# A change to a kernel

A Trainium2 kernel in raw Bass. Each change is traced through the code before it is run; then its result is given, and at the end why.

## The inputs

From the reference program:

~~~python
D_MODEL = 1024
BATCH = 1
SEQ = 256
DEPTH = 2
HEAD_DIM = 64
HEADS_PER_GROUP = 4
ATTN_GROUPS = ((128, 1), (512, 4), (2048, 16))
N_GROUPS = len(ATTN_GROUPS)
ATTN_HEADS = HEADS_PER_GROUP * N_GROUPS
QKV_W = ATTN_HEADS * HEAD_DIM
ATTN_OUT_W = HEADS_PER_GROUP * HEAD_DIM
CONV_W = D_MODEL
CONV_K = 31
D_FF = 2816
ROPE_THETA = 10000.0
EPS = 1e-6
N_BRANCH = 2
N_IN = 3 * QKV_W + 2 * CONV_W + N_BRANCH * D_MODEL
SPLITS = (QKV_W, 2 * QKV_W, 3 * QKV_W, 3 * QKV_W + 2 * CONV_W)
N_MOD = 9
NEG_INF = -1e30
kernel_name = "hybrid_dilated_attn_conformer_conv_macaron"
_drawn_inputs = setup_inputs
def setup_inputs(seed: int = 0) -> dict:
    key = jax.random.key(seed)
    ks = jax.random.split(key, 20)
    f32 = jnp.float32
    nrm = lambda k, shape, scale: (jax.random.normal(k, shape, f32) * scale)
    return {
        "x": nrm(ks[0], (BATCH, SEQ, D_MODEL), 1.0),
        "c": nrm(ks[1], (BATCH, D_MODEL), 1.0),
        "ada_w": nrm(ks[2], (DEPTH, D_MODEL, N_MOD * D_MODEL), 0.5 * D_MODEL ** -0.5),
        "ada_b": nrm(ks[3], (DEPTH, N_MOD * D_MODEL), 0.02),
        "norm_g": 1.0 + nrm(ks[4], (DEPTH, 3, D_MODEL), 0.02),
        "ffn_wg": nrm(ks[5], (DEPTH, 2, D_MODEL, D_FF), D_MODEL ** -0.5),
        "ffn_wu": nrm(ks[6], (DEPTH, 2, D_MODEL, D_FF), D_MODEL ** -0.5),
        "ffn_wd": nrm(ks[7], (DEPTH, 2, D_FF, D_MODEL), D_FF ** -0.5),
        "w_in": nrm(ks[8], (DEPTH, D_MODEL, N_IN), D_MODEL ** -0.5),
        "attn_wo": nrm(ks[9], (DEPTH, ATTN_OUT_W, D_MODEL), ATTN_OUT_W ** -0.5),
        "conv_w": nrm(ks[10], (DEPTH, CONV_K, CONV_W), CONV_K ** -0.5),
        "conv_b": nrm(ks[11], (DEPTH, CONV_W), 0.02),
        "conv_ln_g": 1.0 + nrm(ks[12], (DEPTH, CONV_W), 0.02),
        "conv_ln_b": nrm(ks[13], (DEPTH, CONV_W), 0.02),
        "conv_wo": nrm(ks[14], (DEPTH, CONV_W, D_MODEL), CONV_W ** -0.5),
        "w_out": nrm(ks[15], (DEPTH, D_MODEL, D_MODEL), D_MODEL ** -0.5),
        "final_g": 1.0 + nrm(ks[16], (D_MODEL,), 0.02),
    }
def setup_inputs(seed=0):
    import zlib
    import numpy as np
    out = dict(_drawn_inputs(seed))
    spreads = {}
    factors = {'ada_b': 2.75,
     'norm_g': 7.876,
     'conv_b': 29.986,
     'conv_ln_g': 57.306,
     'conv_ln_b': 51.159,
     'final_g': 8.21}
    for name, (base, spread) in spreads.items():
        noise = np.random.default_rng([zlib.crc32(name.encode()), seed]).standard_normal(out[name].shape)
        drawn = base * np.exp(spread * noise) if base else spread * noise
        out[name] = __import__('jax').numpy.asarray(drawn.astype(out[name].dtype))
    for name, factor in factors.items():
        out[name] = (out[name] * factor).astype(out[name].dtype)
    return out
~~~

## The kernel

This version passes the check below. Parts that the changes do not touch are left out, as marked.

~~~python
import itertools
from contextlib import ExitStack
import concourse.bass as bass
from concourse import mybir
ALU = mybir.AluOpType
ACT = mybir.ActivationFunctionType
AX = mybir.AxisListType
F32 = mybir.dt.float32
F32R = mybir.dt.float32r
BF16 = mybir.dt.bfloat16
P = 128
D = 1024
T = 256
DEPTH = 2
KC = D // P
TT = T // P
FF = 2816
NJ = FF // 256
HD = 64
HPG = 4
NG = 3
# ... lines 22 to 26 left out
GROUPS = 3 * DEPTH
NORMS = GROUPS + 1
PW = 2048
FFN_PANELS = 3 * NJ
M_U, M_QK, M_V0, M_V1, M_G, M_AO, M_G3, M_CO, M_WO = 0, 8, 14, 16, 17, 23, 24, 26, 30
MIX_PANELS = 34
LAYER_PANELS = 2 * FFN_PANELS + MIX_PANELS
PANELS = DEPTH * LAYER_PANELS
# ... lines 35 to 41 stand in the diff
    return p < FIRST_WHOLE or p % LAYER_PANELS - FFN_PANELS in WHOLE
SPLIT_PANELS = [p for p in range(PANELS) if not is_whole(p)]
def splits(p):
    return sum(q < p for q in SPLIT_PANELS)
def ffn_base(f):
    return (f // 2) * LAYER_PANELS + (f % 2) * (FFN_PANELS + MIX_PANELS)
def mix_base(l):
    return l * LAYER_PANELS + FFN_PANELS
# ... lines 50 to 67 stand in the diff
            n = ADA_AT[f + 1] - ADA_AT[f]
            return ADA_AT[f] + min(n, -(-n * i // 24))
    return ADA_AT[0]
C_ADAB, C_NG, C_CW = 0, 9 * KC, 12 * KC
C_CB = C_CW + TAPS * KC
C_LG, C_LB = C_CB + KC, C_CB + 2 * KC
C_LAYER = C_CB + 3 * KC
NPAR = DEPTH * C_LAYER
def decoder_program(nc, x_in, c_row, g_row, params, rope, ident, mask, ada_w, weights, out):
    with ExitStack() as ctx:
        base = (nc.sbuf_base + 31) // 32 * 32
        top = [base]
        def at(offset, name, shape, dt=F32):
            return nc.alloc_sbuf_tensor_at(name, shape, dt, offset=offset)
# ... lines 82 to 92 left out
        def sem(name):
            return ctx.enter_context(nc.semaphore(name))
        raw_at = room(RAW * PW * 4)
        raw = at(raw_at, "raw", [P, RAW, PW])
# ... lines 97 to 99 left out
        hF = sb("hF", [P, KC, T])
        hA_at = room(2 * KC * T * 4, 0)
        hA_hi = at(hA_at, "hA_hi", [P, KC, T], F32R)
        hA_lo = at(hA_at + KC * T * 4, "hA_lo", [P, KC, T], F32R)
        c_bc = sb("c_bc", [P, D])
        gate_bc = sb("gate_bc", [P, D])
        par = sb("par", [P, NPAR])
        mods = sb("mods", [P, GROUPS, 3 * KC])
        modb = sb("modb", [P, GROUPS, 2 * KC])
        gs = sb("gs", [P, GROUPS, KC])
        gcol = sb("gcol", [P, GROUPS, KC])
        mask_all = sb("mask_all", [P, TT * NG * T + P], BF16)
        mask_sb = mask_all[:, 0:TT * NG * T].rearrange("p (q g t) -> p q g t", q=TT, g=NG)
        rope_sb = sb("rope_sb", [P, 2, TT, HD])
        ident_sb = sb("ident_sb", [P, P])
# ... lines 115 to 117 left out
        ssq = sb("ssq", [P, TT])
        std = sb("std", [P, TT])
        rstd = sb("rstd", [P, TT])
# ... lines 121 to 142 left out
        xn_h = at(att_at + 8192, "xn_h", [P, TT, D])
# ... lines 144 to 151 left out
        mid_hi = at(gates_at + 4096, "mid_hi", [P, 2, T], F32R)
        mid_lo = at(gates_at + 6144, "mid_lo", [P, 2, T], F32R)
        end_hi = at(gates_at + 8192, "end_hi", [P, 2, P], F32R)
        end_lo = at(gates_at + 9216, "end_lo", [P, 2, P], F32R)
        product = at(gates_at + 8192, "product", [P, 2, D])
# ... lines 157 to 162 stand in the diff
        ps = ctx.enter_context(nc.psum_tensor("ps", [P, 8, 512], F32))
        S1 = ps[:, 0:2, :].rearrange("p b n -> p (b n)")[:, 0:NG * T].rearrange("p (g t) -> p g t", g=NG)
        S0 = ps[:, 2, 0:NG * P].rearrange("p (g t) -> p g t", g=NG)
        T1 = ps[:, 0:2, :].rearrange("p b n -> p (b n)")[:, 0:6 * P].rearrange("p (g k t) -> p g k t", g=NG, k=TT)
        T0 = S0
# ... lines 168 to 174 stand in the diff
        setup_done, c_ready = sem("setup_done"), sem("c_ready")
        hi_done, lo_done, panel_done = sem("hi_done"), sem("lo_done"), sem("panel_done")
        ada_step, bias_done, mods_done, gcol_done = sem("ada_step"), sem("bias_done"), sem("mods_done"), sem("gcol_done")
        xm_done, x_done, first_done = sem("xm_done"), sem("x_done"), sem("first_done")
        ssq_done, std_done, rstd_done, xn_done = sem("ssq_done"), sem("std_done"), sem("rstd_done"), sem("xn_done")
        hT_done, hf0_done, hf1_done = sem("hT_done"), sem("hf0_done"), sem("hf1_done")
        h_hi_done, h_lo_done = sem("h_hi_done"), sem("h_lo_done")
        half_done, silu_done, mid_done, turn_done = sem("half_done"), sem("silu_done"), sem("mid_done"), sem("turn_done")
        mid_hi_done, mid_lo_done = sem("mid_hi_done"), sem("mid_lo_done")
        sig_done, glu_done, uT_done, cin_done = sem("sig_done"), sem("glu_done"), sem("uT_done"), sem("cin_done")
        rope_mul, rope_done, qT_done, qk_done = sem("rope_mul"), sem("rope_done"), sem("qT_done"), sem("qk_done")
# ... lines 186 to 188 left out
        score_done, max_done, exp_done = sem("score_done"), sem("max_done"), sem("exp_done")
        rden_done, pT_done, probT_done = sem("rden_done"), sem("pT_done"), sem("probT_done")
        pv_done, o_done, oT_done = sem("pv_done"), sem("o_done"), sem("oT_done")
        o_hi_done, o_lo_done = sem("o_hi_done"), sem("o_lo_done")
        ao_done, ya_done = sem("ao_done"), sem("ya_done")
        bn_done, mv_done, ln_std, ln_rstd, ln_xn_done = (
            sem("bn_done"), sem("mv_done"), sem("ln_std"), sem("ln_rstd"), sem("ln_xn_done"))
        bT_done, ln_silu, ln_hi, ln_lo = sem("bT_done"), sem("ln_silu"), sem("ln_hi"), sem("ln_lo")
        co_done, yc_done, y_done, yT_done = sem("co_done"), sem("yc_done"), sem("y_done"), sem("yT_done")
        y_hi_done, y_lo_done = sem("y_hi_done"), sem("y_lo_done")
        final_done = sem("final_done")
# ... lines 200 to 210 stand in the diff
            return xn_q if n in (2, 5) else xn_h
        block = ctx.enter_context(nc.Block())
        @block.sync
        def _(sp):
            def load(p):
                if p >= RAW:
                    sp.wait_ge(panel_done, p - RAW + 1)
                sp.dma_start(raw[:, p % RAW, :], weights[p]).then_inc(raw_in[p % RAW], 16)
            sp.dma_start(c_bc[:], c_row.broadcast_to([P, D])).then_inc(c_in, 16)
            asked = 0
            def load_ada(last):
                nonlocal asked
                for q in range(asked, last):
                    if q >= ADA_RING:
# ... lines 225 to 244 stand in the diff
                    load_ada(min(ada_before(p - 4) + ADA_RING, ADA_AT[1] if p < mix_base(0) else len(ADA)))
            sp.wait_ge(ada_step, len(ADA))
            sp.dma_start(c_bc[:], g_row.broadcast_to([P, D])).then_inc(final_in, 16)
            for tt in range(TT):
                for half in range(2):
                    sp.wait_ge(final_done, 2 * tt + half + 1)
                    c = slice(half * 512, half * 512 + 512)
                    sp.dma_start(out[:, tt, c], xn_h[:, tt, c]).then_inc(out_done, 16)
            sp.wait_ge(out_done, 16 * 4)
# ... lines 254 to 257 left out
        def _(pe):
            hA, hB = (hA_hi, hA_lo), (hB_hi, hB_lo)
            def three(out_ap, stat, mov, start, stop):
                nc.tensor.matmul(out_ap, stat[0], mov[0], start=start, stop=False)
                nc.tensor.matmul(out_ap, stat[0], mov[1], start=False, stop=False)
                return nc.tensor.matmul(out_ap, stat[1], mov[0], start=False, stop=stop)
            def parts(p):
                return w_hi[:, splits(p) % HI, :], w_lo[:, p % RAW, :]
            def ready(p):
                if is_whole(p):
                    pe.wait_ge(raw_in[p % RAW], 16 * (p // RAW + 1))
                else:
                    pe.wait_ge(lo_done, splits(p) + 1)
            def k_half(p, h, tt, b, out_ap, last=None):
                t = slice(tt * P, (tt + 1) * P)
                for i in range(4):
                    k, c = 4 * b + i, slice(512 * i, 512 * i + 512)
                    if is_whole(p):
                        mm = nc.tensor.matmul(out_ap, hF[:, k, t], raw[:, p % RAW, c], start=(k == 0), stop=(k == KC - 1))
                    else:
                        hi, lo = parts(p)
                        mm = three(out_ap, (h[0][:, k, t], h[1][:, k, t]), (hi[:, c], lo[:, c]), k == 0, k == KC - 1)
                if tt == 1:
                    mm.then_inc(panel_done, 1)
                elif last is not None:
                    mm.then_inc(last, 1)
# ... lines 284 to 287 left out
            def two_chunks(p, mids, tt, halves, start, stop, last=None):
                hi, lo = parts(p)
                for half in halves:
                    for kk in range(2):
                        c = slice(kk * D + half * 512, kk * D + half * 512 + 512)
                        mm = three(acc(half, tt), (mids[0][:, kk, :], mids[1][:, kk, :]), (hi[:, c], lo[:, c]),
                                   start and kk == 0, stop and kk == 1)
                if tt == 1 and 1 in halves:
                    mm.then_inc(panel_done, 1)
                elif last is not None and 1 in halves:
# ... lines 298 to 304 stand in the diff
                                                 xn_of(n)[:, tt, k * P:(k + 1) * P], ident_sb[:])
                    mm.then_inc(hT_done, 1)
            def h_ready(n, tt, b):
                pe.wait_ge(h_lo_done, h_at(n, tt, b))
            def gu(j):
                return 4 + 2 * (j % 2)
            def turn(f, j, tts):
# ... lines 312 to 325 stand in the diff
                    for i, (pa, pb) in enumerate(pairs):
                        ready(pa)
                        if i == 0:
                            h_ready(n, tt, 0)
                        k_half(pa, hA, tt, 0, ps[:, banks[i] + tt, :])
                        if i == 1:
                            (between_last if tt else between_first)()
                        ready(pb)
# ... lines 334 to 359 stand in the diff
                j, (pa, pb) = NJ - 1, g[NJ - 1]
                ready(pa)
                k_half(pa, hA, 0, 0, ps[:, gu(j), :])
                turn(f, j - 1, (0, 1))
# ... lines 364 to 376 left out
            def mix(l):
# ... lines 378 to 555 left out
                def y_turn(h):
                    pe.wait_ge(y_done, 4 * l + 2 * h + 2)
                    for c in range(4):
                        for tt in range(TT):
                            k = 4 * h + c
                            mm = nc.tensor.transpose(ps[:, 4 + 2 * h + c // 2, (c % 2) * T + tt * P:(c % 2) * T + (tt + 1) * P],
# ... lines 562 to 579 left out
                w_out(1, 0, 0)
                w_out(1, 1, 0, first_done)
                w_out(0, 1, 1)
# ... lines 583 to 591 stand in the diff
                ffn(2 * l + 1)
        @block.scalar
        def _(act_e):
            def hi(p):
                if p >= PANELS or is_whole(p):
                    return
                s = splits(p)
                act_e.wait_ge(raw_in[p % RAW], 16 * (p // RAW + 1))
                if s >= HI:
                    act_e.wait_ge(panel_done, SPLIT_PANELS[s - HI] + 1)
                nc.scalar.copy(w_hi[:, s % HI, :], raw[:, p % RAW, :]).then_inc(hi_done, 1)
            preloads = itertools.count()
            def preload(func):
                i = next(preloads)
# ... lines 606 to 612 stand in the diff
                                     accum_out=ssq[:, tt:tt + 1]).then_inc(ssq_done, 1)
            def norm_std(n, tt):
                act_e.wait_ge(ssq_done, 2 * n + tt + 1)
# ... lines 616 to 629 stand in the diff
                act_e.wait_ge(gcol_done, g + 1)
                act_e.dma_start(gate_scratch[g], gcol[:, g, :]).then_inc(gate_stored, 16)
            def gate_load(g):
                act_e.wait_ge(gate_stored, 16 * (g + 1))
                if g > 0:
                    act_e.wait_ge(x_done, 4 * g)
# ... lines 636 to 660 stand in the diff
                hi(base + 3)
                norm_full(n, 1)
                norm_hi(n, 1, 0)
                norm_hi(n, 1, 1)
                preload(func)
                hi(base + 4)
# ... lines 667 to 696 stand in the diff
                    if j == 5:
                        gate_store(n)
# ... lines 699 to 716 left out
            def mix(l):
# ... lines 718 to 724 left out
                def conv_input(i):
# ... lines 726 to 728 left out
                    for c in (2 * i, 2 * i + 1):
                        o, b = C_LAYER * l + C_CW + c * TAPS, C_LAYER * l + C_CB + c
                        nc.scalar.activation(work[:, c, :], conv_in[:, c, 0:T], ACT.Identity, bias=par[:, b:b + 1],
                                             scale=par[:, o:o + 1]).then_inc(conv_first, 1)
                def qk_copy(g):
                    for w in range(2):
                        act_e.wait_ge(qT_done, 2 * (NG * l + g) + w + 1)
                        nc.scalar.activation(qkT[:, g, w, :, :], cols(4 + 2 * (g % 2) + w), ACT.Copy,
                                             scale=1.0 if w else HD ** -0.5).then_inc(qk_done, 1)
                def exps(h):
                    for q in range(TT):
                        u = 2 * h + q
                        act_e.wait_ge(max_done, 2 * HPG * l + u + 1)
                        nc.scalar.activation(probs[q][:], S1 if q else S0, ACT.Exp, bias=negmax[:, u:u + 1],
                                             accum_out=den[:, u:u + 1]).then_inc(exp_done, 1)
                def turned(h):
# ... lines 745 to 747 left out
                    nc.scalar.copy(probsT[:, :, 0, 0:P], T0).then_inc(probT_done, 1)
                    act_e.wait_ge(pT_done, 2 * (HPG * l + h) + 2)
                    nc.scalar.copy(probsT[:, :, :, P:T], T1).then_inc(probT_done, 1)
                def gate_copy(i):
                    act_e.wait_ge(panel_done, base + M_G + 2 * i + 2)
                    b = (6, 4)[i]
                    nc.scalar.copy(gates[:, :, 512 * i:512 * i + 512], ps[:, b:b + 2, :]).then_inc(raw_gate_done, 1)
                def o_high():
# ... lines 756 to 761 stand in the diff
                gated(1)
                hi(base + 6)
# ... lines 764 to 815 left out
                for i in range(4):
                    act_e.wait_ge(bT_done, 4 * l + i + 1)
                    for c in range(2):
                        k = 2 * i + c
                        nc.scalar.activation(work[:, k, :], cols(4 + i)[:, c, :], ACT.Silu,
                                             bias=par[:, C_LAYER * l + C_LB + k:C_LAYER * l + C_LB + k + 1],
                                             scale=par[:, C_LAYER * l + C_LG + k:C_LAYER * l + C_LG + k + 1]
# ... lines 823 to 846 left out
                norm_hi(n + 1, 0, 0)
                norm_hi(n + 1, 0, 1)
                hi(end + 2)
            act_e.wait_ge(c_in, 16)
# ... lines 851 to 859 stand in the diff
                ffn(2 * l + 1)
            norm_square(GROUPS, 1)
            norm_std(GROUPS, 1)
        @block.vector
        def _(dve):
            def minus(dst, whole, hi_part):
                return nc.vector.tensor_tensor(dst, whole, hi_part.bitcast(F32), ALU.subtract)
            def lo(p):
                if p >= PANELS or is_whole(p):
                    return
                s = splits(p)
                dve.wait_ge(hi_done, s + 1)
                minus(w_lo[:, p % RAW, :], raw[:, p % RAW, :], w_hi[:, s % HI, :]).then_inc(lo_done, 1)
            def ada(q):
# ... lines 874 to 878 left out
                nc.vector.scalar_tensor_tensor(out=product[:, q % 2, :], in0=ada_raw[:, q % ADA_RING, :], scalar=1.0, in1=c_bc[:],
                                               op0=ALU.mult, op1=ALU.mult,
# ... lines 881 to 887 stand in the diff
                both = modb[:, g, :].rearrange("p (w k) -> p w k", k=KC)
                dve.wait_ge(ada_step, q + 1)
                nc.vector.tensor_tensor(both[:, :, first:last], sums, bias, ALU.add).then_inc(bias_done, 1)
                bias_steps[0] += 1
                dve.wait_ge(bias_done, bias_steps[0])
                o = C_LAYER * (g // 3) + C_NG + (g % 3) * KC
                nc.vector.scalar_tensor_tensor(out=gs[:, g, first:last], in0=both[:, 1, first:last], scalar=1.0,
                                               in1=par[:, o + first:o + last], op0=ALU.add,
                                               op1=ALU.mult).then_inc(mods_done, 1)
# ... lines 897 to 901 left out
            def ada_units(first, last):
                for q in range(first, last):
                    ada(q)
                    g, w, k = ADA[q]
                    if k == KC - 1 and w == 1 and g > 0:
                        finish_norm(g, None, q)
                    elif k == KC - 1 and w == 2:
                        finish_gate(g, q)
            def x_update(b, tt):
# ... lines 911 to 921 left out
                for half in range(2):
                    c = slice(half * 512, half * 512 + 512)
                    dve.wait_ge(xm_done, 4 * b + 2 * tt + half + 1)
                    nc.vector.tensor_tensor(x[:, tt, c], xt[:, half, :], x[:, tt, c], ALU.add).then_inc(x_done, 1)
            def norm_recip(n, tt):
                dve.wait_ge(std_done, 2 * n + tt + 1)
                nc.vector.reciprocal(rstd[:, tt:tt + 1], std[:, tt:tt + 1]).then_inc(rstd_done, 1)
                dve.wait_ge(rstd_done, 2 * n + tt + 1)
            def norm_scale(n, tt):
                norm_recip(n, tt)
# ... lines 932 to 940 stand in the diff
                    op = nc.vector.tensor_scalar(hF[:, k, tt * P:(tt + 1) * P], ps[:, 2 + tt, i * P:(i + 1) * P],
                                                 gs[:, n, k:k + 1], modb[:, n, k:k + 1], ALU.mult, ALU.add)
                op.then_inc(hf1_done, 1)
            def norm_lo(n, tt, b):
                dve.wait_ge(h_hi_done, h_at(n, tt, b))
                t = slice(tt * P, (tt + 1) * P)
                minus(hA_lo[:, 4 * b:4 * b + 4, t], hF[:, 4 * b:4 * b + 4, t],
                      hA_hi[:, 4 * b:4 * b + 4, t]).then_inc(h_lo_done, 1)
            def hidden(f, j, tts):
                u = unit(f, j, tts[0])
# ... lines 951 to 964 stand in the diff
                    minus(lo_part, src, hi_part).then_inc(mid_lo_done, 1)
            def enter(n, base):
                norm_scale(n, 1)
                lo(base + 3)
# ... lines 969 to 972 left out
            def ffn(f):
                base, n, end = ffn_base(f), ffn_norm(f), ffn_base(f) + FFN_PANELS
                def ada_lo(p):
                    if f < 3:
                        ada_units(ada_before(p - 1), ada_before(p))
                    lo(p)
                if f > 0:
                    enter(n, base)
                    hidden(f, 0, (0, 1))
# ... lines 982 to 1000 stand in the diff
                j = NJ - 1
                lo(end - 1)
                mid_low(f, j - 1)
                hidden(f, j, (0,))
# ... lines 1005 to 1018 left out
            def mix(l):
# ... lines 1020 to 1170 left out
                norm_full(n + 1, 0)
                norm_lo(n + 1, 0, 0)
                norm_lo(n + 1, 0, 1)
                x_update(n, 1)
# ... lines 1175 to 1193 stand in the diff
                ffn(2 * l + 1)
            x_update(GROUPS - 1, 1)
            dve.wait_ge(final_in, 16)
            for tt in range(TT):
                norm_recip(GROUPS, tt)
                for half in range(2):
                    c = slice(half * 512, half * 512 + 512)
                    nc.vector.scalar_tensor_tensor(out=xn_h[:, tt, c], in0=x[:, tt, c], scalar=rstd[:, tt:tt + 1],
                                                   in1=c_bc[:, c], op0=ALU.mult, op1=ALU.mult).then_inc(final_done, 1)
def kernel(**inputs):
# ... lines 1204 to 1211 left out
    def rows(v):
        k = v.shape[0] // P
        return v.reshape(k, P, -1).transpose(1, 0, 2)
    def k_halves(w):
        r = rows(w)
        return r[:, 0:4].reshape(P, PW), r[:, 4:8].reshape(P, PW)
    panels = [None] * PANELS
# ... lines 1219 to 1230 stand in the diff
        for i in range(4):
            u = np.concatenate([w[:, u0 + 256 * i:u0 + 256 * i + 256], w[:, u0 + D + 256 * i:u0 + D + 256 * i + 256]], axis=1)
            panels[b + M_U + 2 * i], panels[b + M_U + 2 * i + 1] = k_halves(u)
# ... lines 1234 to 1238 left out
        for i in range(4):
            at = b + (M_G + 2 * i if i < 3 else M_G3)
# ... lines 1241 to 1253 left out
    parts = []
# ... lines 1255 to 1261 left out
    params = np.concatenate(parts, axis=1)
    half = HD // 2
# ... lines 1264 to 1266 left out
    rope = np.stack([np.concatenate([cos, cos], axis=1), np.concatenate([-sin, sin], axis=1)]).astype(np.float32)
    rope = rope.reshape(2, TT, P, HD).transpose(2, 0, 1, 3)
    mask = np.zeros((P, TT, NG, T), np.float32)
# ... lines 1270 to 1286 left out
~~~

## The check

Each version is built for the chip and then run in the instruction-level simulator with its race detector on. The run must end, and the outputs must be finite and agree with the reference within bounds. A version can fail by a data race, a semaphore race, a deadlock, NaN or inf, wrong values, a read of memory that it has not written, or a refusal by the build. The simulator fills memory that was never written with NaN and refuses most reads of bytes that still belong to an earlier tile.

## Change 1, to the kernel above

~~~diff
--- before.py
+++ after.py
@@ -35,7 +35,8 @@
 RAW = 6
 HI = 5
 WHOLE = (5, 7, 9, 11, 13, 15, 18, 20, 22, 25)
-FIRST_WHOLE = 4
+FIRST_WHOLE = 2
+FIRST_UNITS = 4
 QUOTA = (0, 0, 0, 0, 12, 11, 11, 11, 11, 11, 4, 11, 4, 11, 4, 16)
 HEAD_QUOTA = ((10, 10, 6), (11, 11, 7), (9, 9, 4), (12, 16, 4))
 def is_whole(p):
@@ -50,18 +51,21 @@
 def gate_panels(f, j):
     b = ffn_base(f)
     if j < 2:
-        return (b + j, b + 2 + j) if f == 0 else (b + 2 * j, b + 2 * j + 1)
+        return b + 2 * j, b + 2 * j + 1
     return b + 3 * j - 1, b + 3 * j
 def down_panel(f, j):
     b = ffn_base(f)
+    if f == 0 and j < 2:
+        return KC + j
     return b + 4 if j == 0 else b + 32 if j == NJ - 1 else b + 3 * j + 4
 ADA = [(0, w, k) for k in range(KC) for w in range(2)] + [(0, 2, k) for k in range(KC)]
 ADA += [(g, w, k) for g in range(1, GROUPS) for w in range(3) for k in range(KC)]
 ADA_AT = (16, 64, 104, 144)
 ADA_RING = 7
 def ada_before(p):
-    if p < 3:
-        return 16
+    if p < mix_base(0):
+        n = ADA_AT[1] - ADA_AT[0]
+        return ADA_AT[0] + max(0, min(n, -(-n * (p - 9) // 22)))
     for f in range(2 * DEPTH - 2, -1, -1):
         i = p - ffn_base(f) - 7
         if i >= 0 and f < 3:
@@ -157,6 +161,8 @@
         glu_at = room(4096)
         sg = at(glu_at, "sg", [P, TT, 256])
         glu = at(glu_at + 2048, "glu", [P, TT, 256])
+        mid2_hi = at(glu_at, "mid2_hi", [P, 2, T], F32R)
+        mid2_lo = at(glu_at + 2048, "mid2_lo", [P, 2, T], F32R)
         o_hi = at(att_at, "o_hi", [P, 2, T], F32R)
         o_lo = at(att_at + 2048, "o_lo", [P, 2, T], F32R)
         ctx.enter_context(nc.sbuf_tensor("slab", [P, top[0] - base], mybir.dt.uint8, align_bytes=32))
@@ -168,7 +174,10 @@
         def cols(bank):
             return ps[:, bank, :].rearrange("p (c t) -> p c t", t=T)
         gate_scratch = nc.dram_tensor("gate_scratch", (GROUPS, P, KC), F32).ap()
-        consts_in, tables_in, c_in, x_load = sem("consts_in"), sem("tables_in"), sem("c_in"), sem("x_load")
+        ident_in, norms_in, params_in = sem("ident_in"), sem("norms_in"), sem("params_in")
+        tables_in, c_in, x0_load, x1_load = sem("tables_in"), sem("c_in"), sem("x0_load"), sem("x1_load")
+        xn0_done, xn1_done, xT_done, hk_done, unit_done = (
+            sem("xn0_done"), sem("xn1_done"), sem("xT_done"), sem("hk_done"), sem("unit_done"))
         raw_in = [sem(f"raw_in{i}") for i in range(RAW)]
         ada_in = [sem(f"ada_in{i}") for i in range(ADA_RING)]
         gate_stored, gate_in, final_in, out_done = sem("gate_stored"), sem("gate_in"), sem("final_in"), sem("out_done")
@@ -200,11 +209,15 @@
         def ffn_norm(f):
             return 3 * (f // 2) + 2 * (f % 2)
         def h_at(n, tt, b):
-            return 4 * n + (2 * b + tt if n == 0 else 2 * tt + b) + 1
+            return KC + 4 * (n - 1) + 2 * tt + b + 1
         def unit(f, j, tt=0):
             return (NJ + 1) * f + j + tt + 1
-        def mods_at(g, b=1):
-            return b + 1 if g == 0 else g + 2
+        def mods_at(g):
+            return KC + g
+        def unit_bank(f, j):
+            return 2 * j if f == 0 and j < FIRST_UNITS else 4 + 2 * (j % 2)
+        def mid_parts(f, j):
+            return (mid2_hi, mid2_lo) if f == 0 and j in (1, 3) else (mid_hi, mid_lo)
         def acc(half, tt):
             return ps[:, 2 * half + tt, :]
         def xn_of(n):
@@ -225,20 +238,21 @@
                         sp.wait_ge(ada_step, q - ADA_RING + 1)
                     sp.dma_start(ada_raw[:, q % ADA_RING, :], ada_w[q]).then_inc(ada_in[q % ADA_RING], 16)
                 asked = max(asked, last)
-            load_ada(1)
-            sp.dma_start(x[:], x_in).then_inc(x_load, 16)
-            sp.dma_start(ident_sb[:], ident).then_inc(consts_in, 16)
-            sp.dma_start(par[:], params).then_inc(consts_in, 16)
-            load_ada(8)
+            sp.dma_start(x[:, 0, :], x_in[:, 0, :]).then_inc(x0_load, 16)
+            sp.dma_start(x[:, 1, :], x_in[:, 1, :]).then_inc(x1_load, 16)
+            sp.dma_start(ident_sb[:], ident).then_inc(ident_in, 16)
+            load_ada(2)
+            sp.dma_start(par[:, 0:C_CW], params[:, 0:C_CW]).then_inc(norms_in, 16)
             load(0)
-            load(1)
-            load_ada(16)
-            for p in range(2, 6):
+            for k in range(1, KC):
+                load_ada(2 * k + 2)
+                load(k)
+            for p in range(KC, PANELS):
                 load(p)
-            sp.dma_start(rope_sb[:], rope).then_inc(tables_in, 16)
-            sp.dma_start(mask_all[:], mask).then_inc(tables_in, 16)
-            for p in range(6, PANELS):
-                load(p)
+                if p == KC + 1:
+                    sp.dma_start(par[:, C_CW:NPAR], params[:, C_CW:NPAR]).then_inc(params_in, 16)
+                    sp.dma_start(rope_sb[:], rope).then_inc(tables_in, 16)
+                    sp.dma_start(mask_all[:], mask).then_inc(tables_in, 16)
                 if p == ffn_base(1) + 8:
                     sp.wait_ge(hT_done, 4 * 2 + 4)
                 if p < mix_base(0) or ffn_base(1) + 8 <= p < mix_base(1):
@@ -298,7 +312,7 @@
                     mm.then_inc(last, 1)
             def norm_turn(n, tt):
                 for b in range(2):
-                    pe.wait_ge(xn_done, 4 * n + 2 * tt + b + 1)
+                    pe.wait_ge(xn_done, 4 * (n - 1) + 2 * tt + b + 1)
                     for i in range(4):
                         k = 4 * b + i
                         mm = nc.tensor.transpose(ps[:, 2 * b + tt, i * P:(i + 1) * P],
@@ -312,14 +326,16 @@
                 pe.wait_ge(mid_done, unit(f, j, tts[-1] if len(tts) == 1 else 0))
                 for kk in range(2):
                     for tt in tts:
-                        bank, c = (gu(j), kk * T + tt * P) if len(tts) == 2 else (gu(j) + tt, kk * P)
+                        bank = unit_bank(f, j)
+                        bank, c = (bank, kk * T + tt * P) if len(tts) == 2 else (bank + tt, kk * P)
                         mm = nc.tensor.transpose(ps[:, bank, c:c + P], mid[:, tt, kk * P:(kk + 1) * P], ident_sb[:])
                 mm.then_inc(turn_done, 1)
             def down(f, j, tt, halves=(0, 1), last=None):
                 pe.wait_ge(mid_lo_done, unit(f, j, tt if j == NJ - 1 else 0))
                 ready(down_panel(f, j))
                 t = slice(tt * P, (tt + 1) * P)
-                mids = (end_hi, end_lo) if (j, tt) == (NJ - 1, 1) else (mid_hi[:, :, t], mid_lo[:, :, t])
+                mh, ml = mid_parts(f, j)
+                mids = (end_hi, end_lo) if (j, tt) == (NJ - 1, 1) else (mh[:, :, t], ml[:, :, t])
                 two_chunks(down_panel(f, j), mids, tt, halves, j == 0, j == NJ - 1, last)
             def two_groups(pairs, n, banks, between_first, between_last):
                 for tt in range(TT):
@@ -334,26 +350,70 @@
                         if i == 0:
                             h_ready(n, tt, 1)
                         k_half(pb, hA, tt, 1, ps[:, banks[i] + tt, :])
+            def first_turns():
+                for tt in range(TT):
+                    for k in range(KC):
+                        if k % 4 == 0:
+                            pe.wait_ge(xn1_done if tt else xn0_done, k // 4 + 1)
+                        mm = nc.tensor.transpose(ps[:, 4 + k // 2, (k % 2) * T + tt * P:(k % 2) * T + (tt + 1) * P],
+                                                 xn_h[:, tt, k * P:(k + 1) * P], ident_sb[:])
+                        if tt == 1 and k % 2:
+                            mm.then_inc(hT_done, 1)
+            def k_step(k, u, tt):
+                t, c = slice(tt * P, (tt + 1) * P), slice(512 * u, 512 * u + 512)
+                out_ap = ps[:, unit_bank(0, u) + tt, :]
+                if is_whole(k):
+                    return nc.tensor.matmul(out_ap, hF[:, k, t], raw[:, k % RAW, c], start=(k == 0), stop=False)
+                hi, lo = parts(k)
+                return three(out_ap, (hA_hi[:, k, t], hA_lo[:, k, t]), (hi[:, c], lo[:, c]), k == 0, k == KC - 1)
+            def first_units():
+                for k in range(KC - 2):
+                    ready(k)
+                    if is_whole(k):
+                        pe.wait_ge(hk_done, k + 1)
+                    else:
+                        pe.wait_ge(h_lo_done, k + 1)
+                    for u in range(FIRST_UNITS):
+                        if k == 0 and u == 2:
+                            pe.wait_ge(xT_done, 4)
+                        for tt in range(TT):
+                            mm = k_step(k, u, tt)
+                    mm.then_inc(panel_done, 1)
+                for u in range(FIRST_UNITS):
+                    for tt in range(TT):
+                        for k in range(KC - 2, KC):
+                            if u == 0 and tt == 0:
+                                ready(k)
+                                pe.wait_ge(h_lo_done, k + 1)
+                            mm = k_step(k, u, tt)
+                            if u == FIRST_UNITS - 1 and tt == 1:
+                                mm.then_inc(panel_done, 1)
+                    if u < FIRST_UNITS - 1:
+                        mm.then_inc(unit_done, 1)
+                    if u in (1, 2):
+                        turn(0, u - 1, (0, 1))
+                pe.wait_ge(mid_lo_done, unit(0, 1))
             def ffn(f):
                 n = ffn_norm(f)
                 g = [gate_panels(f, j) for j in range(NJ)]
                 if f == 0:
-                    for b in range(2):
-                        for j in range(2):
-                            ready(g[j][b])
-                            for tt in range(TT):
-                                pe.wait_ge(hf1_done if b else hf0_done, tt + 1)
-                                k_half(g[j][b], hA, tt, b, ps[:, gu(j) + tt, :])
-                    turn(f, 0, (0, 1))
+                    first_units()
+                    down(f, 0, 0)
+                    down(f, 0, 1)
+                    turn(f, 2, (0, 1))
+                    down(f, 1, 0)
+                    down(f, 1, 1)
+                    turn(f, 3, (0, 1))
+                    down(f, 2, 0)
+                    down(f, 2, 1)
                 else:
                     two_groups(g[:2], n, (gu(0), gu(1)), lambda: norm_turn(n, 1), lambda: turn(f, 0, (0, 1)))
-                down(f, 0, 0)
-                down(f, 0, 1)
-                for j in range(2, NJ - 1):
-                    if (f, j) == (0, 2):
-                        h_ready(0, 1, 1)
+                    down(f, 0, 0)
+                    down(f, 0, 1)
+                for j in range(2 if f else FIRST_UNITS, NJ - 1):
                     both(g[j][0], hA, 0, gu(j))
-                    turn(f, j - 1, (0, 1))
+                    if f or j > FIRST_UNITS:
+                        turn(f, j - 1, (0, 1))
                     both(g[j][1], hA, 1, gu(j))
                     down(f, j - 1, 0)
                     down(f, j - 1, 1)
@@ -583,9 +643,8 @@
                 w_out(1, 0, 1)
                 norm_turn(n + 1, 0)
                 w_out(1, 1, 1)
-            pe.wait_ge(consts_in, 32)
-            norm_turn(0, 0)
-            norm_turn(0, 1)
+            pe.wait_ge(ident_in, 16)
+            first_turns()
             for l in range(DEPTH):
                 ffn(2 * l)
                 mix(l)
@@ -606,7 +665,7 @@
                 nc.scalar.activation(spare[:, i:i + 1], eps[:], func)
             def norm_square(n, tt):
                 if n == 0:
-                    act_e.wait_ge(x_load, 16)
+                    act_e.wait_ge(x1_load, 16)
                 else:
                     act_e.wait_ge(x_done, 4 * (n - 1) + 2 * tt + 2)
                 nc.scalar.activation(xn_of(n)[:, tt, :], x[:, tt, :], ACT.Square,
@@ -616,14 +675,14 @@
                 nc.scalar.activation(std[:, tt:tt + 1], ssq[:, tt:tt + 1], ACT.Sqrt, bias=eps[:, 0:1],
                                      scale=1.0 / D).then_inc(std_done, 1)
             def norm_full(n, tt):
-                act_e.wait_ge(mods_done, mods_at(n, 0))
+                act_e.wait_ge(mods_done, mods_at(n))
                 act_e.wait_ge(hT_done, 4 * n + 2 * tt + 1)
                 for k in range(4):
                     op = nc.scalar.activation(hF[:, k, tt * P:(tt + 1) * P], ps[:, tt, k * P:(k + 1) * P], ACT.Identity,
                                               bias=modb[:, n, k:k + 1], scale=gs[:, n, k:k + 1])
                 op.then_inc(hf0_done, 1)
             def norm_hi(n, tt, b):
-                act_e.wait_ge(hf1_done if b else hf0_done, 2 * n + tt + 1)
+                act_e.wait_ge(hf1_done if b else hf0_done, 2 * (n - 1) + tt + 1)
                 t = slice(tt * P, (tt + 1) * P)
                 nc.scalar.copy(hA_hi[:, 4 * b:4 * b + 4, t], hF[:, 4 * b:4 * b + 4, t]).then_inc(h_hi_done, 1)
             def gate_store(g):
@@ -636,25 +695,48 @@
                 row = gate_scratch[g:g + 1].rearrange("o p k -> o (p k)")
                 act_e.dma_start(gate_bc[:], row.broadcast_to([P, D])).then_inc(gate_in, 16)
             def silu(f, j, tts):
-                pb = gate_panels(f, j)[1]
                 if tts == (0,):
                     act_e.wait_ge(half_done, f + 1)
+                elif f == 0 and j < FIRST_UNITS - 1:
+                    act_e.wait_ge(unit_done, j + 1)
+                elif f == 0 and j == FIRST_UNITS - 1:
+                    act_e.wait_ge(panel_done, KC)
                 else:
-                    act_e.wait_ge(panel_done, pb + 1)
+                    act_e.wait_ge(panel_done, gate_panels(f, j)[1] + 1)
                 u = unit(f, j, tts[0])
                 if u > 1:
                     act_e.wait_ge(mid_done, u - 1)
-                bank = 4 + 2 * (j % 2)
+                bank = unit_bank(f, j)
                 nc.scalar.activation(act[:, tts[0]:tts[-1] + 1, :], ps[:, bank + tts[0]:bank + tts[-1] + 1, 0:256],
                                      ACT.Silu).then_inc(silu_done, 1)
             def mid_high(f, j, tt=None):
-                bank = 4 + 2 * (j % 2)
+                bank = unit_bank(f, j)
                 act_e.wait_ge(turn_done, unit(f, j, tt or 0))
                 if tt is None:
-                    nc.scalar.copy(mid_hi[:], cols(bank)).then_inc(mid_hi_done, 1)
+                    nc.scalar.copy(mid_parts(f, j)[0][:], cols(bank)).then_inc(mid_hi_done, 1)
                 else:
                     src = ps[:, bank + tt, 0:2 * P].rearrange("p (k t) -> p k t", t=P)
                     nc.scalar.copy(end_hi[:] if tt else mid_hi[:, :, 0:P], src).then_inc(mid_hi_done, 1)
+            def first_norm():
+                for i in range(4):
+                    act_e.wait_ge(hT_done, i + 1)
+                    nc.scalar.copy(hF[:, 2 * i:2 * i + 2, :], cols(4 + i)).then_inc(xT_done, 1)
+                    if i == 0:
+                        first_full(0)
+                preload(ACT.Silu)
+                first_hi(0)
+                for k in range(1, KC):
+                    first_full(k)
+                    first_hi(k)
+                    hi(k)
+            def first_full(k):
+                act_e.wait_ge(xT_done, k // 2 + 1)
+                act_e.wait_ge(mods_done, k + 1)
+                nc.scalar.activation(hF[:, k, :], hF[:, k, :], ACT.Identity, bias=modb[:, 0, k:k + 1],
+                                     scale=gs[:, 0, k:k + 1]).then_inc(hk_done, 1)
+            def first_hi(k):
+                act_e.wait_ge(hk_done, k + 1)
+                nc.scalar.copy(hA_hi[:, k, :], hF[:, k, :]).then_inc(h_hi_done, 1)
             def enter(n, base, func):
                 norm_square(n, 1)
                 norm_std(n, 1)
@@ -667,30 +749,36 @@
             def ffn(f):
                 base, n, end = ffn_base(f), ffn_norm(f), ffn_base(f) + FFN_PANELS
                 if f == 0:
-                    for tt in range(TT):
-                        norm_full(0, tt)
-                    preload(ACT.Silu)
-                    hi(4)
-                    for b in range(2):
-                        for tt in range(TT):
-                            norm_hi(0, tt, b)
+                    first_norm()
+                    hi(8)
+                    silu(f, 0, (0, 1))
+                    silu(f, 1, (0, 1))
+                    mid_high(f, 0)
+                    hi(9)
+                    silu(f, 2, (0, 1))
+                    mid_high(f, 1)
+                    hi(10)
+                    silu(f, 3, (0, 1))
+                    hi(11)
+                    hi(12)
+                    mid_high(f, 2)
+                    hi(13)
+                    mid_high(f, 3)
+                    hi(14)
                 else:
                     enter(n, base, ACT.Silu)
-                silu(f, 0, (0, 1))
-                hi(base + 5)
-                if f == 0:
-                    silu(f, 1, (0, 1))
-                    mid_high(f, 0)
-                else:
+                    silu(f, 0, (0, 1))
+                    hi(base + 5)
                     mid_high(f, 0)
                     silu(f, 1, (0, 1))
-                hi(base + 6)
-                hi(base + 7)
-                hi(base + 8)
-                for j in range(2, NJ - 1):
+                    hi(base + 6)
+                    hi(base + 7)
+                    hi(base + 8)
+                for j in range(2 if f else FIRST_UNITS, NJ - 1):
                     pa = gate_panels(f, j)[0]
                     hi(pa + 4)
-                    mid_high(f, j - 1)
+                    if f or j > FIRST_UNITS:
+                        mid_high(f, j - 1)
                     hi(pa + 5)
                     silu(f, j, (0, 1))
                     hi(pa + 6)
@@ -756,6 +844,8 @@
                     act_e.wait_ge(oT_done, l + 1)
                     nc.scalar.copy(o_hi[:], cols(3)).then_inc(o_hi_done, 1)
                 enter(n, base, ACT.Sigmoid)
+                if l == 0:
+                    act_e.wait_ge(params_in, 16)
                 gated(0)
                 hi(base + 5)
                 conv_input(0)
@@ -851,9 +941,13 @@
             nc.scalar.activation(c_bc[:], c_bc[:], ACT.Silu).then_inc(c_ready, 1)
             act_e.wait_ge(setup_done, 2)
             preload(ACT.Sqrt)
-            for tt in range(TT):
-                norm_square(0, tt)
-                norm_std(0, tt)
+            norm_std(0, 0)
+            norm_square(0, 1)
+            norm_std(0, 1)
+            act_e.wait_ge(rstd_done, 2)
+            for half in range(2):
+                c = slice(half * 512, half * 512 + 512)
+                nc.scalar.activation(xn_h[:, 1, c], x[:, 1, c], ACT.Copy, scale=rstd[:, 1:2]).then_inc(xn1_done, 1)
             for l in range(DEPTH):
                 ffn(2 * l)
                 mix(l)
@@ -881,7 +975,7 @@
                                                accum_out=mods[:, g, n:n + 1]).then_inc(ada_step, 1)
             bias_steps = [0]
             def finish_norm(g, b, q):
-                first, last = (0, KC) if b is None else (4 * b, 4 * b + 4)
+                first, last = (0, KC) if b is None else (b, b + 1)
                 o = C_LAYER * (g // 3) + C_ADAB + (g % 3) * 3 * KC
                 bias = par[:, o:o + 2 * KC].rearrange("p (w k) -> p w k", k=KC)[:, :, first:last]
                 sums = mods[:, g, 0:2 * KC].rearrange("p (w k) -> p w k", k=KC)[:, :, first:last]
@@ -932,9 +1026,9 @@
                 for half in range(2):
                     c = slice(half * 512, half * 512 + 512)
                     nc.vector.tensor_scalar(xn_of(n)[:, tt, c], x[:, tt, c], rstd[:, tt:tt + 1], None,
-                                            ALU.mult).then_inc(xn_done, 1)
+                                            ALU.mult).then_inc(xn_done if n else xn0_done, 1)
             def norm_full(n, tt):
-                dve.wait_ge(mods_done, mods_at(n, 1))
+                dve.wait_ge(mods_done, mods_at(n))
                 dve.wait_ge(hT_done, 4 * n + 2 * tt + 2)
                 for i in range(4):
                     k = 4 + i
@@ -951,14 +1045,15 @@
                 dve.wait_ge(silu_done, u)
                 if u > 1:
                     dve.wait_ge(turn_done, unit(f, j - 1) if j else u - 1)
-                bank, c = 4 + 2 * (j % 2), slice(tts[0], tts[-1] + 1)
+                bank, c = unit_bank(f, j), slice(tts[0], tts[-1] + 1)
                 nc.vector.tensor_tensor(mid[:, c, :], act[:, c, :], ps[:, bank + tts[0]:bank + tts[-1] + 1, 256:512],
                                         ALU.mult).then_inc(mid_done, 1)
             def mid_low(f, j, tt=None):
-                bank = 4 + 2 * (j % 2)
+                bank = unit_bank(f, j)
                 dve.wait_ge(mid_hi_done, unit(f, j, tt or 0))
                 if tt is None:
-                    minus(mid_lo[:], cols(bank), mid_hi[:]).then_inc(mid_lo_done, 1)
+                    hi_part, lo_part = mid_parts(f, j)
+                    minus(lo_part[:], cols(bank), hi_part[:]).then_inc(mid_lo_done, 1)
                 else:
                     src = ps[:, bank + tt, 0:2 * P].rearrange("p (k t) -> p k t", t=P)
                     hi_part, lo_part = (end_hi[:], end_lo[:]) if tt else (mid_hi[:, :, 0:P], mid_lo[:, :, 0:P])
@@ -982,19 +1077,28 @@
                     lo(base + 5)
                     mid_low(f, 0)
                     hidden(f, 1, (0, 1))
+                    lo(base + 6)
+                    lo(base + 7)
                 else:
-                    lo(3)
-                    lo(4)
+                    lo(8)
                     hidden(f, 0, (0, 1))
-                    lo(5)
                     hidden(f, 1, (0, 1))
                     mid_low(f, 0)
-                lo(base + 6)
-                lo(base + 7)
-                for j in range(2, NJ - 1):
+                    lo(9)
+                    hidden(f, 2, (0, 1))
+                    mid_low(f, 1)
+                    hidden(f, 3, (0, 1))
+                    ada_lo(10)
+                    ada_lo(11)
+                    ada_lo(12)
+                    mid_low(f, 2)
+                    ada_lo(13)
+                    mid_low(f, 3)
+                for j in range(2 if f else FIRST_UNITS, NJ - 1):
                     pa = gate_panels(f, j)[0]
                     ada_lo(pa + 3)
-                    mid_low(f, j - 1)
+                    if f or j > FIRST_UNITS:
+                        mid_low(f, j - 1)
                     ada_lo(pa + 4)
                     hidden(f, j, (0, 1))
                     ada_lo(pa + 5)
@@ -1175,19 +1279,27 @@
                 lo(end + 2)
             nc.vector.memset(eps[:], EPS).then_inc(setup_done, 1)
             dve.wait_ge(c_ready, 1)
-            ada_units(0, 3)
-            for tt in range(TT):
-                norm_scale(0, tt)
-            ada_units(3, 8)
-            dve.wait_ge(consts_in, 32)
-            finish_norm(0, 0, 7)
-            ada_units(8, 16)
-            finish_norm(0, 1, 15)
-            norm_full(0, 0)
-            norm_full(0, 1)
-            for b in range(2):
-                for tt in range(TT):
-                    norm_lo(0, tt, b)
+            def first_lo(k):
+                dve.wait_ge(h_hi_done, k + 1)
+                minus(hA_lo[:, k, :], hF[:, k, :], hA_hi[:, k, :]).then_inc(h_lo_done, 1)
+            dve.wait_ge(x0_load, 16)
+            nc.vector.scalar_tensor_tensor(out=xn_h[:, 0, :], in0=x[:, 0, :], scalar=1.0, in1=x[:, 0, :], op0=ALU.mult,
+                                           op1=ALU.mult, accum_out=ssq[:, 0:1]).then_inc(ssq_done, 1)
+            norm_scale(0, 0)
+            dve.wait_ge(c_ready, 1)
+            ada_units(0, 1)
+            norm_recip(0, 1)
+            ada_units(1, 2)
+            dve.wait_ge(norms_in, 16)
+            finish_norm(0, 0, 1)
+            for k in range(1, KC):
+                ada_units(2 * k, 2 * k + 2)
+                finish_norm(0, k, 2 * k + 1)
+                if k == 1:
+                    first_lo(0)
+                lo(k)
+                first_lo(k)
+            dve.wait_ge(params_in, 16)
             for l in range(DEPTH):
                 ffn(2 * l)
                 mix(l)
@@ -1219,12 +1331,19 @@
     for l in range(DEPTH):
         for s in range(2):
             f = 2 * l + s
+            first = []
             for j in range(NJ):
                 c = slice(256 * j, 256 * j + 256)
                 gu = np.concatenate([a["ffn_wg"][l, s][:, c], a["ffn_wu"][l, s][:, c]], axis=1)
                 pa, pb = gate_panels(f, j)
-                panels[pa], panels[pb] = k_halves(gu)
+                if f == 0 and j < FIRST_UNITS:
+                    first.append(rows(gu))
+                else:
+                    panels[pa], panels[pb] = k_halves(gu)
                 panels[down_panel(f, j)] = rows(a["ffn_wd"][l, s][c]).reshape(P, PW)
+            if f == 0:
+                for k in range(KC):
+                    panels[k] = np.concatenate([r[:, k] for r in first], axis=1)
         w, b = a["w_in"][l], mix_base(l)
         qkv = NG * 256
         u0, g0 = 3 * qkv, 3 * qkv + 2 * D
~~~

### Trace

1. Hunks in order.
 - FIRST_WHOLE 4→2, new FIRST_UNITS=4: moves `splits` and the `w_hi` slots.
 - Panels: f=0 units 0–3 take panels 0–7 k-wise, `down_panel` 8 and 9 for j=0,1; new `ada_before` below 33.
 - `mid2_hi/lo` alias `sg/glu` at glu_at.
 - New semaphores replace `consts_in` and `x_load`; `h_at`, `mods_at`, `unit_bank`, `mid_parts` change.
 - Sync: split x and par loads, ada interleaved with panels 0–7, tables after panel 9.
 - PE: `first_turns` (banks 4–7), `first_units` (banks 0–7), new f=0 down/turn order.
 - ACT: tt=1 normalisation, `first_norm`, new silu/hi order. DVE: tt=0 square, per-k `finish_norm`, `first_lo`, new hidden/lo order.
 - Host: panels 0–7 packed by k.

2. Packing. `panels[k]` concatenates four `rows(gu)[:, k]` of width 512, giving 2048. `k_step` reads `512 * u`. Gate is 0:256 and up 256:512, as `silu` and `hidden` read. Gate pairs for j=4 are 11,12; `down_panel(0,2)`=10, (0,3)=13, (0,4)=16. Panels 0–32 are each filled once, and PE consumes 0–7, 8, 9, 10, 11, 12, 13 in that order, so counted `panel_done` matches panel numbers.

3. Head norm. DVE squares x[:,0] after `x0_load` and raises `ssq_done` to 1. Can ACT's increment confuse that count? ACT's `norm_std(0, 0)` waits for 1 before `norm_square(0, 1)` issues, so 2 can come only from ACT. The junk squares in xn_h are overwritten later: DVE's rewrite follows `std_done` 1, hence `ssq_done` 1; ACT's follows `rstd_done` 2, hence `ssq_done` 2. Both write-after-write pairs are ordered.
 The new ACT Copy has a [P,1] scale; the Trainium skill's ScalarE page allows scale as a per-partition pointer, and nothing printed gives it a pointer bias.

4. Transposes. tt=0 waits `xn0_done` 1 and 2, tt=1 waits `xn1_done` 1 and 2. `hT_done` rises at tt=1, k odd: 4 in all, as before, so later `4 * n + ...` waits hold. ACT copies cols(4+i), covering k=2i,2i+1 and both tt, after `hT_done` i+1. PE meanwhile is in another bank. Units 2,3 write banks 4–7 only after `xT_done` 4.

5. Counts after norm 0. `hf0_done`, `hf1_done` and `xn_done` get nothing for n=0, and waits use n-1. `h_hi_done` and `h_lo_done` get 8, so `h_at(1,0,0)` = 9. `mods_done` gets 8, so `mods_at(1)` = 9. These agree.

6. par. `finish_norm(0, k, ...)` reads C_ADAB and C_NG, below C_CW=12*KC of layer 0, after `norms_in`. Layer 1 and the conv columns come with `params_in`: DVE waits before `ffn`, ACT before `gated(0)` and `conv_input`. `finish_norm` at b=k uses slice k:k+1; ADA units 2k,2k+1 are (0,0,k) and (0,1,k), so its sums exist. ACT reads column k while DVE writes k+1: disjoint bytes.

7. Could the head deadlock? Sync k=6 waits `ada_step` 7 and then `panel_done` 1; k=7 waits `ada_step` 9 and `panel_done` 2. Panels 0,1 are whole, so PE needs hk 1 and 2, which need mods 1 and 2, from ada units 0–3, already loaded. ACT `first_full(0)` blocks on mods 1; DVE reaches that through `norm_recip(0, 1)`, needing std 2, issued earlier on ACT. DVE `lo(2)` needs `hi(2)`, which ACT issues after `first_hi(2)`, needing only mods 3, raised before `lo(2)`. `hi(7)` has s=5 and waits `panel_done` 3: panel 2 needs `lo(2)` and `first_lo(2)`, earlier on DVE. No cycle appears.

8. Tail of the first units. PE: u=0 → unit_done 1; u=1 → 2, `turn(0,0)` on mid_done 1; u=2 → 3, `turn(0,1)` on mid_done 2; u=3 → panel_done 7, 8; then mid_lo_done 2. ACT: hi(8) on panel_done 4; silu 0,1; mid_high 0 on turn 1; hi(9) on panel_done 5; silu 2; mid_high 1 on turn 2; hi(10); silu 3 on panel_done 8. DVE: lo(8), hidden 0, hidden 1 on turn 1, mid_low 0, lo(9), hidden 2 on turn 2, mid_low 1, hidden 3 on turn 3. Turn 3 is `turn(0,2)`, after down 0, which needs lo(8) and mid_lo 2, both earlier on DVE.

9. Do the down accumulators hit banks still read? They are banks 0–3, holding units 0 and 1 and their transposes. `pe.wait_ge(mid_lo_done, unit(0, 1))` = 2 follows both mid_high and mid_low reads. Unit 4 rewrites bank 4 after down 2, which waited mid_lo 3; unit 5 rewrites bank 6 after down 3, which waited mid_lo 4. ACT and DVE overlaps pair different banks: silu 1 on 2,3 waits mid_done 1; mid_high 2 on bank 4 beside hidden 3 on 6,7.
 Each unit's accumulation owns its bank per tt, so a `start` at k=0 clears no partner's bits, as the skill's PSUM page requires.

10. mid buffers. Unit 2 rewrites mid_hi after turn 3, queued behind down 0; unit 3 rewrites mid2 after turn 4, behind down 1. MATMULs complete in program order per the skill's TensorE page, so the turn count covers those reads. mid2 needs 2×256×4=2048 bytes each, filling the 4096 of glu_at exactly. The aliases `sg/glu` belong to the mix, which follows all ffn panels; the exact line there is left out.

11. Rings further on. hi(11), hi(12) wait panel_done 7, 8; hi(13) waits 9 (down 0); hi(14) waits 10 (down 1). Those downs wait for panels 8, 9 and mid_lo 2, and down 1 also stands behind `turn(0,2)`, on mid_done 3. A `w_lo` slot p%6 is rewritten after `hi`, whose raw load waited for panel p-6.
 Ada: ada_before(9)=16, (10)=19, (12)=23, (13)=25, (14)=27, (15)=30, (31)=64. Sync at p=8 loads to 23, waiting ada_step at most 16, all before DVE leaves the head. Units 23,24 for ada_lo(13) load at p=14 (19+7=26), after panel_done 9: down 0 is free by then. ada_lo(15) needs p=16, panel_done 11: down 2 needs lo(10) and mid_low 2, both before. ada_lo(16) needs p=17, panel_done 12: gate panel 11, whose lo is done. The middle keeps this spacing; the last trip j=9 calls ada_lo 29–31, ending at 64, and lo(32) follows.
 finish_gate for group 0 is at unit 23 in ada_lo(13), before ACT's gate_store at j==5.

12. ACT hi calls run 2–14 and then 15–32 without gap; DVE lo runs 2–13, 14–31, 32. Both skip 0, 1 as whole, so splits-based counts agree.

13. Weighing: no fault was found. The riskiest new access is down 0 writing banks 0–3 where the first units lived; the `mid_lo_done` wait for unit(0, 1) closes it. Remaining risk is in left-out lines and the scale operand of the Copy. The forecast is a pass.

Verdict before the run: it passes the check (chance of passing: 83 in 100).

### Result

The version passed the check. It also gave the right result on a Trainium2 chip.

## Why change 1 passed

A near version deadlocked:

~~~text
DeadlockException: Deadlock detected!
simulate(): machine quiescent with 6 timeline(s) still parked — deadlock:
  Core 0: DVE waits for an instruction of its own.
  Core 0: DVE is stuck at I-8009 (TensorScalarPtr, kernel.py:974): ada_step (Sem134) is 16 and must be >= 18. DVE I-8009 (TensorScalarPtr, kernel.py:974) would add 1, but DVE is stuck at it; 124 more instructions would add to it.
  Core 0: SP is stuck at I-182 (DMACopy, kernel.py:240): ada_step (Sem134) is 16 and must be >= 17. DVE I-8009 (TensorScalarPtr, kernel.py:974) would add 1, but DVE is stuck at it; 124 more instructions would add to it.
[cut]
~~~

From that version to this one:

~~~diff
--- before.py
+++ after.py
@@ -64,8 +64,7 @@
 ADA_RING = 7
 def ada_before(p):
-    if p < 3 + 6:
-        return 16
     if p < mix_base(0):
-        return ADA_AT[0] + min(48, -(-48 * (p - 8) // 23))
+        n = ADA_AT[1] - ADA_AT[0]
+        return ADA_AT[0] + max(0, min(n, -(-n * (p - 9) // 22)))
     for f in range(2 * DEPTH - 2, -1, -1):
         i = p - ffn_base(f) - 7
@@ -1297,7 +1296,8 @@
                 ada_units(2 * k, 2 * k + 2)
                 finish_norm(0, k, 2 * k + 1)
-                first_lo(k - 1)
+                if k == 1:
+                    first_lo(0)
                 lo(k)
-            first_lo(KC - 1)
+                first_lo(k)
             dve.wait_ge(params_in, 16)
             for l in range(DEPTH):
~~~

The easiest place to break is the seam between the head's ada units and the first `ada_lo` call. The head ends with `ada_units(2 * k, 2 * k + 2)` at k=7, so units 0 to 15 are done and `ada_step` is 16. After that `lo(8)` and `lo(9)` are plain, and the first call is `ada_lo(10)`, which runs `ada_units(ada_before(9), ada_before(10))`. The new `-(-n * (p - 9) // 22)` is 0 at p=9, so the range is 16 to 19 and no unit is lost.

In the near version `ada_before(9)` was 16+3=19 and `ada_before(10)` was 21, so `ada_lo(10)` began at unit 19 and units 16 to 18 never ran. The message fits: `ada_step` is 16, DVE must see 18 at an instruction that itself adds 1, and "124 more instructions would add to it". From unit 19 to the last of 144 there are 125, which is that one plus 124. SP waits for 17, the value `sp.wait_ge(ada_step, q - ADA_RING + 1)` gives for q=23. The wait for 18 is likely the two-slot `product` reuse, whose line is left out.

The deciding rule comes from the code: successive `ada_units` ranges must meet, because every wait counts all earlier units.

The trace in hindsight. The forecast was right. Step 11 came nearest to deciding it: it computed `ada_before(9)=16` and followed the ada loads. It did not say that `lo(9)` is plain, so that `ada_lo(10)` is the first call and must start at 16; the seam was passed over rather than closed. The run settles step 7's deadlock question and step 11's ring question. It also settles step 13's doubt about the Copy's scale operand, on the simulator and on the chip. Step 10 rested on left-out mix lines for the reuse of `sg`/`glu`.

To carry over. When a schedule function hands out work as ranges between successive values, and some call sites are plain, check that the first range handed out starts exactly where the earlier work stopped.
